# A change to a kernel

A Trainium2 kernel in Tile. Each change is traced through the code before it is run; then its result is given, and at the end why.

## The inputs

From the reference program:

~~~python
D_MODEL = 1024
BATCH = 1
SEQ = 1024
DEPTH = 2
HEAD_DIM = 64
N_HEADS = D_MODEL // HEAD_DIM
INNER = N_HEADS * HEAD_DIM
ROT_DIM = HEAD_DIM // 4
ROPE_THETA = 500000.0
DSWA_GROUPS = ((128, 1), (512, 4), (2048, 16))
N_GROUPS = len(DSWA_GROUPS)
BLOCK = 128
N_MIXERS = 2
EPS = 1e-6
FOX_IN = 4 * INNER + N_HEADS
DSW_IN = 3 * N_GROUPS * INNER + INNER
kernel_name = "fox_dilated_swa_gated_hybrid"
_drawn_inputs = setup_inputs
def setup_inputs(seed: int = 0) -> dict:
    key = jax.random.key(seed)
    ks = jax.random.split(key, 13)
    n_fox = (DEPTH + 1) // N_MIXERS
    n_dsw = DEPTH // N_MIXERS
    f32 = jnp.float32
    x = jax.random.normal(ks[0], (BATCH, SEQ, D_MODEL), f32)
    offset = jax.random.randint(ks[1], (BATCH, 1), 0, 4096, dtype=jnp.int32)
    positions = offset + jnp.arange(SEQ, dtype=jnp.int32)[None, :]
    norm_g = 1.0 + 0.02 * jax.random.normal(ks[2], (DEPTH, D_MODEL), f32)
    fox_w_in = jax.random.normal(ks[3], (n_fox, D_MODEL, FOX_IN), f32) * D_MODEL ** -0.5
    fox_b_f = jax.random.uniform(ks[4], (n_fox, N_HEADS), f32, minval=1.0, maxval=4.0)
    fox_q_norm = 1.0 + 0.02 * jax.random.normal(ks[5], (n_fox, HEAD_DIM), f32)
    fox_k_norm = 1.0 + 0.02 * jax.random.normal(ks[6], (n_fox, HEAD_DIM), f32)
    fox_w_out = jax.random.normal(ks[7], (n_fox, INNER, D_MODEL), f32) * (2 * INNER) ** -0.5
    dsw_w_in = jax.random.normal(ks[8], (n_dsw, D_MODEL, DSW_IN), f32) * D_MODEL ** -0.5
    dsw_q_norm = 1.0 + 0.02 * jax.random.normal(ks[9], (n_dsw, N_GROUPS, HEAD_DIM), f32)
    dsw_k_norm = 1.0 + 0.02 * jax.random.normal(ks[10], (n_dsw, N_GROUPS, HEAD_DIM), f32)
    dsw_w_out = jax.random.normal(ks[11], (n_dsw, INNER, D_MODEL), f32) * (2 * INNER) ** -0.5
    return {"x": x, "positions": positions, "norm_g": norm_g,
            "fox_w_in": fox_w_in, "fox_b_f": fox_b_f, "fox_q_norm": fox_q_norm,
            "fox_k_norm": fox_k_norm, "fox_w_out": fox_w_out,
            "dsw_w_in": dsw_w_in, "dsw_q_norm": dsw_q_norm, "dsw_k_norm": dsw_k_norm,
            "dsw_w_out": dsw_w_out}
def setup_inputs(seed=0):
    import zlib
    import numpy as np
    out = dict(_drawn_inputs(seed))
    spreads = {}
    factors = {'norm_g': 8.0, 'fox_q_norm': 8.0, 'fox_k_norm': 8.0, 'dsw_q_norm': 8.0, 'dsw_k_norm': 8.0}
    for name, (base, spread) in spreads.items():
        noise = np.random.default_rng([zlib.crc32(name.encode()), seed]).standard_normal(out[name].shape)
        drawn = base * np.exp(spread * noise) if base else spread * noise
        out[name] = __import__('jax').numpy.asarray(drawn.astype(out[name].dtype))
    for name, factor in factors.items():
        out[name] = (out[name] * factor).astype(out[name].dtype)
    return out
~~~

## The kernel

This version passes the check below. Parts that the changes do not touch are left out, as marked.

~~~python
import heapq
from contextlib import ExitStack
import numpy as np
import concourse.bass as bass
import concourse.tile as tile
from concourse import mybir
from concourse.masks import make_identity
from concourse._compat import with_exitstack
F32 = mybir.dt.float32
F32R = mybir.dt.float32r
F16 = mybir.dt.float16
BF16 = mybir.dt.bfloat16
I32 = mybir.dt.int32
AF = mybir.ActivationFunctionType
ALU = mybir.AluOpType
AX = mybir.AxisListType
PSUM = bass.MemoryType.PSUM
DRAM = bass.MemoryType.DRAM
P = 128
D = 1024
S = 1024
KT = D // P
NT = S // P
NH = 16
HD = 64
NHP = NH // 2
ROT = HD // 4
NG = 3
EPS = 1e-6
THETA = 500000.0
# ... lines 31 to 36 stand in the diff
    if g == 0:
        return slice(t * P, (t + 1) * P, 1)
    if g == 1:
        z, b = t // 2, t % 2
        return slice(z + 512 * b, z + 512 * b + 4 * 127 + 1, 4)
    return slice(t, t + 8 * 127 + 1, 8)
def tile_cols(g, t):
    if g < 2:
        return slice(t * P, (t + 1) * P, 1)
    a = 2 * P * (t % 4) + t // 4
    return slice(a, a + 2 * 127 + 1, 2)
class Flow:
    def __init__(self):
        self.now = self.seq = 0
        self.heap = []
    def at(self, slot, fn):
        heapq.heappush(self.heap, (slot, self.seq, fn))
        self.seq += 1
# ... lines 55 to 62 left out
def trunk(ctx, tc, ins, out, cfg):
# ... lines 64 to 67 left out
    norm_g, gains, b_f = ins["norm_g"], ins["gains"], ins["b_f"]
    w_fox, w_dsw = ins["w_fox"], ins["w_dsw"]
    w_fgate, w_fo, w_gate, w_do = ([ins[f"{n}{i}"] for i in range(3)] for n in ("w_fgate", "w_fo", "w_gate", "w_do"))
    def pool(name, bufs, space=None):
# ... lines 72 to 74 left out
    const = pool("const", 1)
    w_p = pool("w", 1)
    sb = pool("sb", 2)
    sm = pool("sm", 4)
    ps_pj = pool("ps_pj", 3, PSUM)
    ps_s = pool("ps_s", 3, PSUM)
    ps_o = pool("ps_o", 2, PSUM)
    dram = pool("dram", 1, DRAM)
    flow = Flow()
    layer = {}
    def next_layer(bufs):
# ... lines 86 to 88 left out
        layer["cm"] = tc.tile_pool(name="layer", bufs=1)
        layer["pool"] = layer["cm"].__enter__()
    def lay(shape, dtype, name, tag):
        return layer["pool"].tile(shape, dtype, name=name, tag=tag, bufs=layer["bufs"][tag])
    next_layer(cfg["l1"])
    y_d = dram.tile([S, D], F32, name="y_d")
    x1_d = dram.tile([D, S], F32, name="x1_d")
    xn_d = dram.tile([D, S], F32, name="xn_d")
    xm_d = dram.tile([D, S], F32, name="xm_d")
    c_d = dram.tile([NH, S], F32, name="c_d")
    gs_d = dram.tile([S, D], F32, name="gs_d")
    og_d = dram.tile([2, NHP, S, 132], F32, name="og_d")
    ident = const.tile([P, P], F32, name="ident")
    make_identity(nc, ident)
    band = const.tile([P, 2 * P], F32, name="band")
    nc.gpsimd.memset(band, 0.0)
    nc.gpsimd.affine_select(band, band, [[-1, 2 * P]], ALU.is_ge, NEG, base=P, channel_multiplier=1)
    nc.gpsimd.affine_select(band, band, [[1, 2 * P]], ALU.is_ge, NEG, base=0, channel_multiplier=-1)
    tri = band[:, P:]
    ident_b = const.tile([P, P], BF16, name="ident_b")
# ... lines 109 to 115 stand in the diff
    ek = const.tile([P, 4], F32, name="ek")
    iek = const.tile([P, 4], F32, name="iek")
    def pow2_floor(dst, src):
        nc.vector.tensor_single_scalar(dst.bitcast(I32), src.bitcast(I32), 0x7F800000, ALU.bitwise_and)
    def gain_tables():
        gb = lay([P, 4, 2, HD], F32, name="gb", tag="ga")
        nc.sync.dma_start(gb, gains.partition_broadcast(P))
        nc.vector.scalar_tensor_tensor(gr[:, :, 1], gb[:, :, 0], HD ** -0.5, gb[:, :, 1], ALU.mult, ALU.mult)
        nc.vector.memset(gr[:, :, 0], 1.0)
        nc.vector.tensor_reduce(ek, gb[:, :, 1, :ROT], AX.X, ALU.max, apply_absolute_value=True)
        pow2_floor(ek, ek)
        nc.vector.tensor_scalar(ek, ek, 2.0 ** -60, 2.0 ** 60, ALU.max, ALU.min)
        nc.vector.reciprocal(iek, ek)
# ... lines 129 to 140 left out
    def rotary_tables():
# ... lines 142 to 147 left out
        ang, hi, rnd, acc, tmp = (rt[:, i] for i in range(5))
        lo = ang
# ... lines 150 to 152 left out
        inv = 1.0 / (2.0 * np.pi)
# ... lines 154 to 164 left out
        nc.vector.scalar_tensor_tensor(acc, hi, c3, acc, ALU.mult, ALU.add)
        for src, cc in ((lo, c1), (hi, c2), (hi, c1)):
            nc.vector.tensor_scalar(tmp, src, cc, None, ALU.mult)
# ... lines 168 to 170 left out
        tp = float(np.nextafter(np.float32(2.0 * np.pi), np.float32(0)))
        nc.scalar.activation(sn[:, :, half:], acc, AF.Sin, scale=tp)
        nc.scalar.activation(sn[:, :, :half], acc, AF.Sin, scale=-tp)
        nc.vector.tensor_scalar(acc, acc, 0.25, None, ALU.add)
        wrap(acc)
        nc.scalar.activation(cs[:, :, :half], acc, AF.Sin, scale=tp)
        nc.vector.tensor_copy(cs[:, :, half:], cs[:, :, :half])
        exp_tables()
# ... lines 179 to 184 stand in the diff
    peak = const.tile([P, 2, 3 * NT], F32, name="peak")
    ones_f = sb.tile([P, P], F32, name="ones_f", tag="n2k", bufs=cfg["nb"])
# ... lines 187 to 198 stand in the diff
            ws = ps_s.tile([P, 512], F32, name="ws", tag="s")[:, :n]
# ... lines 200 to 263 stand in the diff
        for k in range(KT):
            for i, (a, j) in enumerate(((xh, 0), (xh, 1), (xl, 0))):
                nc.tensor.matmul(ps[:, :n], a[:, k, cols], w.slab(k, j), start=(k == 0 and i == 0), stop=(k == KT - 1 and i == 2))
            if k % 2:
                flow.tick()
        return ps
    def project_t(h, w, done):
        under["ps"] = None
        n = w.n // P
        todo = []
        for b in range(2):
            ms = [[m] for m in range(n)] if h else [list(range(n))]
            for mm in ms:
                for ks in [range(KT)] if h else [range(4), range(4, KT - 1), range(KT - 1, KT)]:
                    todo.extend((b, m, k) for m in mm for k in ks)
        s0 = flow.now
        ps = {}
        for i, (b, m, k) in enumerate(todo):
            if h == 0:
                assert all((t, (k > 3) + (k > 6)) in turned for t in range(4 * b, 4 * b + 4)), (b, k, turned)
            if k == 0:
                ps[m] = ps_pj.tile([P, 512], F32, name="pj", tag="pj")
            for x, (j, a) in enumerate(((0, yh), (0, yl), (1, yh))):
                nc.tensor.matmul(ps[m], w.slab(k, j)[:, m * P : (m + 1) * P], a[:, k, 512 * b : 512 * (b + 1)], start=(k == 0 and x == 0), stop=(k == KT - 1 and x == 2))
            if k == KT - 1:
                done(b, PARTS[h][0] // P + m, ps[m])
            while (flow.now - s0) * len(todo) < 4 * NT * (i + 1):
                flow.tick()
    def transpose_rows(row, k0, n, t, layer):
        pt = ps_s.tile([P, 512], F32, name="pt", tag="s")
        for j in range(n):
            nc.tensor.transpose(pt[:, j * P : (j + 1) * P], row[:, j * P : (j + 1) * P], ident)
        pv = pt[:, : n * P].rearrange("p (k s) -> p k s", k=n)
        dh = yh[:, k0 : k0 + n, t * P : (t + 1) * P]
        c = sy[:, layer : layer + 1]
        with tc.high_priority(cfg["ph_"]):
            nc.scalar.activation(dh, pv, AF.Copy, scale=c)
            nc.vector.scalar_tensor_tensor(yl[:, k0 : k0 + n, t * P : (t + 1) * P], pv, c, dh, ALU.mult, ALU.subtract)
    def inv_sqrt(y, v, n, a):
        nc.scalar.activation(y, v, AF.Ln)
        nc.scalar.activation(y, y, AF.Exp, scale=-0.5)
# ... lines 305 to 324 stand in the diff
    def y_scale_end(layer):
        c = sy[:, layer : layer + 1]
        nc.vector.tensor_mul(c, c, low[:, layer : layer + 1])
    def heads_begin():
# ... lines 329 to 335 stand in the diff
            ps[:, : 4 * HD].rearrange("p (a b d) -> p a b d", a=2, b=2),
            gr[:, gi].unsqueeze(2).broadcast_to([P, 2, 2, HD]),
        )
        nc.scalar.activation(sq[:, t % 2], ps[:, : 4 * HD], AF.Square)
        if t % 2:
# ... lines 341 to 348 stand in the diff
        nc.vector.tensor_reduce(w["ss"], sq.rearrange("p i (b d) -> p i b d", d=HD), AX.X, ALU.add)
        v = w["v"] = sm.tile([P, 2, 4], F32, name="rs_v", tag="rs_v4")
        nc.vector.tensor_scalar(v, w["ss"], 1.0 / HD, eps, ALU.mult, ALU.add)
    def heads_pair(gi, t, hd):
        u, sq, w = hd
        if gi > 0:
            half = ROT // 2
            ti = (gi - 1) * NT + t
            c = cs[:, ti : ti + 2].unsqueeze(2)
            s = sn[:, ti : ti + 2].unsqueeze(2)
            ra = sm.tile([P, 2, 4, ROT], F32, name="ra", tag="ra", bufs=2)
            rb = sm.tile([P, 2, 4, ROT], F32, name="rb", tag="rb", bufs=2)
            nc.gpsimd.tensor_mul(ra, u[:, :, :, :ROT], c.broadcast_to([P, 2, 4, ROT]))
# ... lines 362 to 367 left out
        nc.scalar.activation(r, r, AF.Exp, scale=-0.5)
# ... lines 369 to 376 left out
        def turn():
            qk_t = lay([P, 12, P], F16, name="qk_t", tag="qk_t")
# ... lines 379 to 389 left out
    def scores(s, qk, i, e, keys, more):
        c0 = 0
        for kk, j, cnt in keys:
            for h, blk in enumerate((2 + e, 4 + e)):
                nc.tensor.matmul(
                    s[:, c0 : c0 + cnt * P].rearrange("p (c s) -> p c s", c=cnt),
                    qk[:, i, blk],
                    kk[:, j : j + cnt, e],
                    start=(h == 0),
                    stop=(h == 1 and not more),
# ... lines 400 to 412 stand in the diff
                pg = project(w, tile_cols(0, t))
                if w.n > n:
                    after(t, pg[:, n : w.n], w.inv)
                ps = pg[:, :n]
                e = sb.tile([P, n], F32, name="ge", tag="n2k", bufs=cfg["nb"])
                nc.vector.tensor_scalar(e, ps, w.inv, -44.0, ALU.mult, ALU.max)
                nc.scalar.activation(e, e, AF.Exp, scale=-1.0)
                nc.scalar.activation(e, e, AF.Ln, bias=1.0)
                nc.scalar.activation(e, e, AF.Exp, scale=-1.0)
# ... lines 422 to 429 stand in the diff
        for p, acc in exps:
            nc.scalar.activation(p, p, AF.Exp, bias=acc, scale=-1.0)
        for e, cols, p, pool_l in splits:
            if cfg["ph"]:
                nc.scalar.copy(ph[:, e, 0, cols], p)
            else:
                nc.vector.tensor_copy(ph[:, e, 0, cols], p)
            (nc.gpsimd if pool_l else nc.vector).tensor_sub(ph[:, e, 1, cols], p, ph[:, e, 0, cols])
        nc.sync.dma_start_transpose(pt, ph.rearrange("p e a k -> p (e a k)"))
        return pt.rearrange("p (e a k) s -> p e a k s", a=2, e=ne)
    def pv(o, e, blocks, vt):
        n = len(blocks)
        for b, (hi, lo, j) in enumerate(blocks):
            nc.tensor.matmul(o[:, e, :], hi, vt[:, j, e, HD:], start=(b == 0), stop=False, skip_group_check=True)
            nc.tensor.matmul(o[:, e, :HD], hi, vt[:, j, e, :HD], start=False, stop=False, skip_group_check=True)
            nc.tensor.matmul(o[:, e, :], lo, vt[:, j, e, HD:], start=False, stop=(b == n - 1), skip_group_check=True)
    exp_tables()
    gt = const.tile([P, KT], F32, name="gt")
    gt2 = const.tile([P, KT], F32, name="gt2")
# ... lines 449 to 456 stand in the diff
            nc.sync.dma_start(xts[t, h].rearrange("p (k s) -> p k s", k=4), ins["xt"][t, :, 4 * h : 4 * h + 4, :])
    def load_row(t):
        xrs[t] = lay([P, D], F32, name="xrow", tag="ptt")
        nc.sync.dma_start(xrs[t], x[t * P : (t + 1) * P, :])
    def row_factor(t):
        xr = xrs.pop(t)
        v = sm.tile([P, 4], F32, name="nv", tag="nv")
        nc.scalar.activation(xr, xr, AF.Square, accum_out=v[:, 1:2])
        nc.vector.tensor_scalar(v[:, 0:1], v[:, 1:2], 1.0 / D, EPS, ALU.mult, ALU.add)
# ... lines 466 to 523 stand in the diff
    bfb = const.tile([P, NH], F32, name="bfb")
    nc.sync.dma_start(bfb, b_f.partition_broadcast(P))
    zt = lay([P, NT, NH], F32, name="zt", tag="p")
    def forget_logits(t, ps, inv):
        nc.vector.scalar_tensor_tensor(zt[:, t], ps, inv, bfb, ALU.mult, ALU.add)
        if t < NT - 1:
            return
        a = lay([P, NT, NH], F32, name="fa", tag="p")
        nc.vector.scalar_tensor_tensor(a, zt, -1.0, zt, ALU.mult, ALU.max)
        nc.scalar.activation(a, a, AF.Exp, scale=-1.0)
        nc.scalar.activation(a, a, AF.Ln, bias=1.0)
        nc.vector.tensor_scalar(zt, zt, -1.0, 0.0, ALU.mult, ALU.max)
# ... lines 536 to 556 left out
    def load_bc(hp, h, es=(0, 1)):
# ... lines 558 to 560 left out
    def fox_tile(hp, t, kts, vt, sl):
# ... lines 562 to 568 left out
        ps = {0: [], 1: []}
        def score(e, c):
            a, b = pieces[c]
            if e == 0 and c == 0:
                gs = st["gs"] = lay([P, P], F32, name="gsf", tag="gsl")
# ... lines 574 to 592 left out
            pl = (cfg["pl"] & 1, cfg["pl"] >> 1 & 1)
            if c < len(pieces) - 1 or both and e == 0:
                return
            if both:
# ... lines 597 to 601 left out
                pt = p_transpose(2, nk, exps, splits)
                for i in range(2):
                    ptl[i] = [(pt[:, i, 0, j], pt[:, i, 1, j], j) for j in range(t + 1)]
            else:
                exps = [(p, accs[e]) for p in ps[e]]
                splits = [(0, slice(*pieces[i]), ps[e][i], pl[i]) for i in range(2)]
                pt = p_transpose(1, nk, exps, splits)
# ... lines 609 to 621 left out
                nc.vector.scalar_tensor_tensor(y[:, e * HD : (e + 1) * HD], o[:, e, :HD], rec[:, e : e + 1], st["gs"][:, e * HD : (e + 1) * HD], ALU.mult, ALU.mult)
# ... lines 623 to 627 left out
        for e in range(2):
            for c in range(len(pieces)):
                urgent(lambda e=e, c=c: score(e, c), "ps", sl + ts[e * len(pieces) + c])
            urgent(lambda e=e: values(e), "pv", sl + LP + tv[e])
    def turn_y(t, g, slots):
        for h, (n, (s0, s1)) in enumerate(zip((4, 3), slots)):
            def load(h=h, n=n, s1=s1):
                yt = lay([P, 512], F32, name="yt", tag="ga")
                nc.sync.dma_start(yt[:, : n * P], y_d[tile_rows(g, t), 512 * h : 512 * h + n * P])
                def go():
                    transpose_rows(yt, 4 * h, n, t, g)
                    turned.add((t, h))
                flow.at(s1, go)
            flow.at(s0, load)
    def turn_last(y, t, s, layer):
        def go():
# ... lines 644 to 654 stand in the diff
            flow.at(s0 + 8, lambda: y_scale(0))
        if hp == NHP - 1:
            y_scale_end(0)
        for h, e, slot in cfg["bc"]:
# ... lines 659 to 670 stand in the diff
                    flow.at(flow.now + (6 if hp < NHP - 1 else 4), lambda turn=turn, kts=kts: kts.append(turn()))
                for i in range(2):
                    tt = t - 1 + i
                    fox_tile(hp, tt, kts, vt, s0 + (cfg["due"][tt] if hp < NHP - 1 else 4 * tt + 18))
# ... lines 675 to 681 stand in the diff
    def grown(b, m, ps):
        xr = sb.tile([P, 512], F32, name="xr", tag="n2k", bufs=cfg["nb"])
        nc.sync.dma_start(xr, ins["xp"][m, b])
        xv = xr.rearrange("p (z s) -> p z s", z=4)
        nc.vector.scalar_tensor_tensor(xv, ps.rearrange("p (s z) -> p z s", z=4), w.inv, xv, ALU.mult, ALU.add)
        nc.sync.dma_start(halves(x1_d, m, b), xv)
        xg = lay([P, 512], F32, name="xg", tag="p")
        nc.scalar.activation(xg, xr, AF.Copy, scale=gt2[:, m : m + 1])
        nc.sync.dma_start(halves(xn_d, m, b), xg.rearrange("p (z s) -> p z s", z=4))
        if m == 0:
            nc.scalar.activation(acc[:, b], xr, AF.Square)
        else:
            sq = lay([P, 512], F32, name="nsq", tag="p")
# ... lines 695 to 701 left out
    def factors(b):
# ... lines 703 to 705 left out
        y = fac2[b] = lay([P, 512], F32, name="fy", tag="qk_t")
        nc.vector.tensor_scalar(v, so, 1.0 / D, EPS, ALU.mult, ALU.add)
        inv_sqrt(y, v, 1, a)
    def take(b, m):
        xs = lay([P, 2, 512], F32, name="xs", tag="ptt")
        for i in range(2):
            nc.sync.dma_start(xs[:, i].rearrange("p (z s) -> p z s", z=4), halves(xn_d, m + i, b))
        def split(i):
            nc.vector.tensor_mul(xs[:, i], xs[:, i], fac2[b])
            xv = xs[:, i].rearrange("p (z s) -> p z s", z=4)
            dh, dl = (a[:, m + i, 512 * b : 512 * (b + 1)].rearrange("p (s z) -> p z s", z=4) for a in (xh, xl))
            nc.scalar.copy(dh, xv)
            (nc.gpsimd if i else nc.vector).tensor_sub(dl, xv, dh)
# ... lines 719 to 725 stand in the diff
        if h == 2:
            for b, (loads, t0) in enumerate((((14, 15, 18, 21), 23), ((30, 31, 34, 37), 39))):
                for m in range(0, KT, 2):
                    def get(b=b, m=m, s1=s0 + t0 + m):
                        split = take(b, m)
                        for i in range(2):
# ... lines 732 to 743 stand in the diff
            odd_keys()
    masks = {}
    def odd_keys():
        par_i = lay([P, P], I32, name="par_i", tag="gsl")
        nc.gpsimd.iota(par_i, [[1, P]], base=P, channel_multiplier=-1)
        nc.vector.tensor_single_scalar(par_i, par_i, 1, ALU.bitwise_and)
        par = lay([P, P], F32, name="par", tag="par")
# ... lines 751 to 757 stand in the diff
        look, at = [], [0]
        for i in range(2):
            b = ((t0 + i), i, 0)[g]
            look.append([t0 + i - 1, t0 + i] if b > 0 else [t0 + i])
            at.append(at[i] + 2 * len(look[i]) * P)
        n = at[2]
        st = {}
        def score():
            st["p"] = lay([P, n], F32, name="p", tag="p")
            st["dst"] = get()
            ss = [ps_s.tile([P, 512], F32, name="s2", tag="s") for e in range(2)]
# ... lines 769 to 773 left out
            for i in range(2):
                acc = st["dst"][:, i, :, 65]
                nb = len(look[i])
# ... lines 777 to 782 left out
            ph = lay([P, 2, n], F16, name="ph", tag="ph")
            pt = st["pt"] = lay([P, 2, n // P, P], F16, name="ptt", tag="ptt")
# ... lines 785 to 787 left out
        def values():
            pt, dst = st["pt"], st["dst"]
            ob = ps_o.tile([P, 512], F32, name="ob", tag="o")
            o = ob[:, : N2 * (HD + 1)].rearrange("p (i e d) -> p i e d", i=2, e=2)
            for i in range(2):
                nb = len(look[i])
# ... lines 794 to 832 left out
    def load_cmb(hp, t, cmb):
        assert all((hp, g, i) in written for g, i in [(0, i) for i in range(NT)] + [(2, t // 2), (2, t // 2 + 4)])
        cmb[1] = lay([P, CB, P], F32, name="gsd", tag="gsl")
        for gg in range(2):
            nc.sync.dma_start(
                cmb[0][:, 1 + gg].rearrange("p t e d -> p t (e d)"),
                pair_rows(og_d[gg, hp], t),
            )
        nc.sync.dma_start(cmb[1], pair_rows(gs_d[:, hp * P : (hp + 1) * P], t))
    def reload_x(t):
        for h in range(2):
            xt = lay([P, 4, P], F32, name="x2", tag="ga")
            nc.sync.dma_start(xt, xm_d.rearrange("(h k p) c -> h p k c", k=4, p=P)[h, :, :, t * P : (t + 1) * P])
            def split(h=h, xt=xt):
                dh = xh[:, 4 * h : 4 * h + 4, t * P : (t + 1) * P]
                nc.scalar.copy(dh, xt)
# ... lines 849 to 860 stand in the diff
                reload_x(t)
            ps = project(w, tile_cols(g, t))
# ... lines 863 to 869 stand in the diff
            with tc.high_priority(cfg["ph_"]):
                qks = [qks[-1], heads_pair(g + 1, t0, hd)()]
            if g != 1:
                def done(og, ob, g=g, hp=hp, t0=t0):
                    nc.scalar.copy(og[:, :, :, : HD + 1], ob[:, : N2 * (HD + 1)].rearrange("p (i e d) -> p i e d", i=2, e=2))
                    rows = og_d[g // 2, hp].rearrange("(i p) d -> i p d" if g == 0 else "(p i) d -> i p d", p=P)
                    nc.sync.dma_start(rows[t0 : t0 + 2].rearrange("i p d -> p i d"), og.rearrange("p i e d -> p i (e d)"))
                    written.update(((hp, g, t0), (hp, g, t0 + 1)))
                dsw_pair(g, t0, qks, vt, done, lambda: lay([P, 2, 2, 66], F32, name="og", tag="og"), LSD, LPD)
            else:
                cmb = {}
                def get(cmb=cmb):
                    cmb[0] = lay([P, 3, CB, 2, 66], F32, name="cmb", tag="cmb")
                    return cmb[0][:, 0]
                def done(dst, ob, hp=hp, t=t, cmb=cmb):
                    if hp == NHP - 1:
                        combine(hp, t, cmb, ob)
                    else:
                        flow.at(flow.now + 1, lambda: combine(hp, t, cmb, ob))
                dsw_pair(g, t0, qks, vt, done, get, LSD, LPD)
                flow.at(flow.now + LSD + 2, lambda hp=hp, t0=t0, cmb=cmb: load_cmb(hp, t0, cmb))
                flow.at(flow.now + LSD + LPD - 5, lambda cmb=cmb: weigh(cmb))
# ... lines 892 to 898 stand in the diff
        nc.sync.dma_start(xr, x1_d[m * P : (m + 1) * P, c])
# ... lines 900 to 911 stand in the diff
    wi = a["fox_w_in"][0]
    wd = a["dsw_w_in"][0]
    def parts(w):
        w = w.reshape(KT, P, D).transpose(1, 0, 2)
        return [c(w[:, :, c0 : c0 + n]) for c0, n in PARTS]
    r = {}
    r["x"] = c(a["x"][0])
    ps = a["positions"][0]
    cols = [ps[tile_rows(g, t)] for g in range(3) for t in range(NT)]
    r["xt"] = c(r["x"].reshape(NT, P, KT, P).transpose(0, 3, 2, 1))
    r["xp"] = c(r["x"].reshape(2, P, 4, KT, P).transpose(3, 0, 4, 2, 1).reshape(KT, 2, P, 512))
    for i, nm in enumerate(("norm_gt", "norm_gt2")):
        r[nm] = c(a["norm_g"][i].reshape(KT, P).T)
# ... lines 925 to 938 left out
def kernel(**inputs):
# ... lines 940 to 944 left out
    for name, arr in arrays.items():
        feed[f"in_{name}"] = arr
        ins[name] = nc.dram_tensor(f"in_{name}", arr.shape, mybir.dt.from_np(arr.dtype), kind="ExternalInput").ap()
# ... lines 948 to 952 left out
~~~

## The check

Each version is built for the chip and then run in the instruction-level simulator with its race detector on. The run must end, and the outputs must be finite and agree with the reference within bounds. A version can fail by a data race, a semaphore race, a deadlock, NaN or inf, wrong values, a read of memory that it has not written, or a refusal by the build. The simulator fills memory that was never written with NaN and refuses most reads of bytes that still belong to an earlier tile. Tile gives a tile its slot at its first write; tiles of one tag take their slots in the order in which the code first writes them, while other ready work may be reordered; a deadlock over slots is found when the kernel is built.

## Change 1, to the kernel above

~~~diff
--- before.py
+++ after.py
@@ -31,6 +31,7 @@
 NEG = -1.0e30
 BIG = 3.0e38
 CB = 2
+VS = 2.0 ** -15
 PARTS = ((0, 384), (384, 256), (640, 384))
 N2 = 2 * CB
 def tile_rows(g, t):
@@ -109,7 +110,8 @@
     nc.vector.tensor_copy(ident_b, ident)
     tri_b = const.tile([P, P], BF16, name="tri_b")
     nc.vector.tensor_copy(tri_b, tri)
-    xh, xl, yh, yl = (const.tile([P, KT, S], F16, name=n) for n in ("xh", "xl", "yh", "yl"))
+    xh, xl = (const.tile([P, KT, S], F16, name=n) for n in ("xh", "xl"))
+    yh, yl = xh, xl
     gr = const.tile([P, 4, 2, HD], F32, name="gr")
     sg = const.tile([P, 4], F32, name="sg")
     isg = const.tile([P, 4], F32, name="isg")
@@ -179,6 +181,7 @@
     def exp_tables():
         tc.keep_in_program_order(nc.scalar.preload_act_table_set("natural_log_exp_and_others"))
     sx = const.tile([P, 2], F32, name="sx")
+    isx = const.tile([P, 2], F32, name="isx")
     sy = const.tile([P, 2], F32, name="sy")
     low = const.tile([P, 2], F32, name="low")
     nc.vector.memset(low, 2.0 ** 60)
@@ -187,12 +190,13 @@
     nc.vector.memset(ones_f, 1.0)
     ones = const.tile([P, P], F32R, name="ones")
     nc.vector.tensor_copy(ones, ones_f)
-    def root_floor(e, q, lo, hi):
-        nc.vector.tensor_scalar(e, q, 1, 0x7FC00000, ALU.logical_shift_right, ALU.bitwise_and)
+    def root_floor(q):
+        e = q.bitcast(I32)
+        nc.vector.tensor_scalar(e, e, 1, 0x7FC00000, ALU.logical_shift_right, ALU.bitwise_and)
         nc.vector.tensor_scalar(e, e, float(127 << 22), None, ALU.add)
         nc.vector.tensor_single_scalar(e, e, 0x7F800000, ALU.bitwise_and)
-        nc.vector.tensor_scalar(e, e, float((127 + lo) << 23), float((127 + hi) << 23), ALU.max, ALU.min)
-    def spread_sums(src, n):
+        return e
+    def spread_sums(src, n, lo, hi):
         if under.get("ps") is not None:
             ws = under["ps"][:, 384 : 384 + n]
         else:
@@ -200,64 +204,77 @@
         nc.tensor.matmul(ws, ones.bitcast(src.dtype), src, start=True, stop=True)
         v1 = sm.tile([P, 1], F32, name="v1", tag="v1")
         nc.vector.tensor_reduce(v1, ws, AX.X, ALU.add)
+        nc.vector.tensor_scalar(v1, v1, lo, hi, ALU.max, ALU.min)
         return v1
     under = {}
     turned = set()
     class Weights:
-        def __init__(self, src, n, layer, kind):
-            self.src, self.n, self.layer, self.kind = src, n, layer, kind
+        def __init__(self, src, layer, kind):
+            self.src, self.n, self.layer, self.kind = src, src.shape[2], layer, kind
             self.raw, self.pairs = {}, {}
-            self.vm = sm.tile([P, KT // 2], F32, name="vm", tag="vm")
-            self.vm2 = sm.tile([P, KT // 2], F32R, name="vm2", tag="vm2")
         def load(self, i):
-            self.raw[i] = w_p.tile([P, 2, 384], F32, name="raw", tag="raw", bufs=4)
+            self.raw[i] = w_p.tile([P, 2, 384], F32, name="raw", tag="raw", bufs=cfg["rbufs"])
             nc.sync.dma_start(self.raw[i][:, :, : self.n], self.src[:, 2 * i : 2 * i + 2, :])
         def bound(self, i):
-            nc.vector.tensor_reduce(self.vm[:, i : i + 1], self.raw[i][:, :, : self.n], AX.XY, ALU.max, apply_absolute_value=True)
+            if not hasattr(self, "vm"):
+                self.vm = sm.tile([P, KT // 2], F32, name="vm", tag="vm")
+                self.vm2 = sm.tile([P, KT // 2], F32R, name="vm2", tag="vm2")
+            raw = self.raw[i][:, :, : self.n]
+            if i % 2:
+                jk = sb.tile([P, 2, self.n], F16, name="jk", tag="jk", bufs=1)
+                nc.scalar.activation(jk, raw, AF.Square, accum_out=self.vm[:, i : i + 1])
+            else:
+                nc.vector.tensor_reduce(self.vm[:, i : i + 1], raw, AX.XY, ALU.max, apply_absolute_value=True)
             if i == KT // 2 - 1:
-                nc.vector.tensor_mul(self.vm2, self.vm, self.vm)
+                v = [a.rearrange("p (a b) -> p a b", b=2) for a in (self.vm, self.vm2)]
+                nc.scalar.activation(v[1][:, :, 0], v[0][:, :, 0], AF.Square)
+                nc.scalar.copy(v[1][:, :, 1], v[0][:, :, 1])
         def scale(self):
-            v1 = spread_sums(self.vm2, KT // 2)
-            e = v1.bitcast(I32)
-            root_floor(e, e, -16, 40)
-            f = self.f = sm.tile([P, 6], F32, name="ws_f", tag="ws_f")
-            sw, t2, inv = (f[:, i : i + 1] for i in range(3))
-            self.sw, self.inv = sw, inv
-            nc.vector.tensor_scalar(sw.bitcast(I32), e, -1.0, float(268 << 23), ALU.mult, ALU.add)
-            by = sy if self.kind == "out" else sx
-            nc.vector.tensor_mul(t2, sw, by[:, self.layer : self.layer + 1])
-            nc.vector.reciprocal(inv, t2)
+            e = root_floor(spread_sums(self.vm2, KT // 2, 2.0 ** -40, 2.0 ** 60))
+            f = self.f = sm.tile([P, 5], F32, name="ws_f", tag="ws_f")
+            self.sw, t2, self.inv = (f[:, i : i + 1] for i in range(3))
+            by, ly = sy if self.kind == "out" else sx, slice(self.layer, self.layer + 1)
+            nc.vector.tensor_scalar(self.sw.bitcast(I32), e, -1.0, float(268 << 23), ALU.mult, ALU.add)
+            if self.kind == "qkv":
+                nc.vector.tensor_scalar(t2, self.sw, by[:, ly], 2.0, ALU.mult, ALU.max)
+                nc.vector.tensor_scalar(self.sw, t2, 2.0 ** 30, isx[:, ly], ALU.min, ALU.mult)
+                nc.vector.tensor_scalar(t2, t2, 2.0 ** 30, None, ALU.min)
+                self.t2, self.eps = t2, f[:, 3:4]
+                nc.scalar.activation(self.eps, t2, AF.Square, scale=EPS ** 0.5)
+                nc.vector.tensor_tensor(low[:, ly], low[:, ly], self.sw, ALU.min)
+            else:
+                nc.vector.tensor_mul(t2, self.sw, by[:, ly])
             if self.kind != "qkv":
-                return
-            self.eps, self.col, self.vs = (f[:, i : i + 1] for i in range(3, 6))
-            nc.vector.scalar_tensor_tensor(self.eps, t2, EPS, t2, ALU.mult, ALU.mult)
-            nc.vector.tensor_scalar(self.col, t2, 2.0 ** -15, 2.0 ** -14, ALU.mult, ALU.max)
-            nc.vector.tensor_scalar(self.col, self.col, 2.0 ** 15, None, ALU.min)
-            nc.vector.tensor_mul(self.vs, self.col, inv)
-            lw = low[:, self.layer : self.layer + 1]
-            nc.vector.tensor_tensor(lw, lw, sw, ALU.min)
+                nc.vector.reciprocal(self.inv, t2)
         def split(self, i, own=False):
             raw, n = self.raw[i][:, :, : self.n], self.n
             w = self.pairs[i] = w_p.tile([P, 2, 2, 384], F16, name="w", tag="w", bufs=cfg["wbufs"])
-            if own or (cfg["wl"][self.layer] >> i) & 1:
+            if own or i != cfg["wpool"]:
                 nc.scalar.activation(w[:, 0, :, :n], raw, AF.Copy, scale=self.sw)
                 nc.vector.scalar_tensor_tensor(w[:, 1, :, :n], raw, self.sw, w[:, 0, :, :n], ALU.mult, ALU.subtract)
             else:
-                nc.gpsimd.tensor_scalar(raw, raw, self.sw, None, ALU.mult)
+                nc.gpsimd.tensor_scalar(raw, raw, self.sw, 1.0, ALU.mult, ALU.mult)
                 nc.scalar.copy(w[:, 0, :, :n], raw)
                 nc.gpsimd.tensor_sub(w[:, 1, :, :n], raw, w[:, 0, :, :n])
         def slab(self, k, j):
             return self.pairs[k // 2][:, j, k % 2, : self.n]
-        def ahead(self):
-            s0 = flow.now
-            for i in range(KT // 2):
-                flow.at(s0 + cfg["wload"][i], lambda i=i: self.load(i))
-                flow.at(s0 + cfg["wbound"][i], lambda i=i: self.bound(i))
-                flow.at(s0 + cfg["wsplit"][i], lambda i=i: self.split(i))
-            flow.at(s0 + cfg["wscale"], self.scale)
-            return self
-    def part(src, i, layer, kind):
-        return Weights(src[i], src[i].shape[2], layer, kind)
+    order = [(hp, 0) for hp in range(NHP)] + [(hp, g) for hp in range(NHP) for g in (2, 1)]
+    blocks = [Weights(a, 0, "gate") for a in w_fgate] + [Weights(w_fox[hp], 0, "qkv") for hp in range(NHP)]
+    blocks += [Weights(a, 0, "out") for a in w_fo] + [Weights(a, 1, "gate") for a in w_gate]
+    blocks += [Weights(w_dsw[g, hp], 1, "qkv") for hp, g in order] + [Weights(a, 1, "out") for a in w_do]
+    upto = [0]
+    def next_block():
+        i, s0 = upto[0], flow.now
+        upto[0] += 1
+        for j in range(KT // 2):
+            if i + 2 < len(blocks):
+                flow.at(s0 + cfg["wload"][j], lambda j=j: blocks[i + 2].load(j))
+            if i + 1 < len(blocks):
+                flow.at(s0 + cfg["wbound"][j], lambda j=j: blocks[i + 1].bound(j))
+                flow.at(s0 + cfg["wsplit"][j], lambda j=j: blocks[i + 1].split(j))
+        if i + 1 < len(blocks):
+            flow.at(s0 + cfg["wscale"], blocks[i + 1].scale)
+        return blocks[i]
     def project(w, cols):
         n = w.n
         ps = under["ps"] = ps_pj.tile([P, 512], F32, name="pj", tag="pj")
@@ -305,20 +322,25 @@
         nc.vector.tensor_mul(a, y, y)
         nc.vector.scalar_tensor_tensor(a, a, -0.5, v, ALU.mult, ALU.mult)
         nc.vector.scalar_tensor_tensor(y, a, 1.5, y, ALU.add, ALU.mult)
-    def load_gbc(layer):
-        gbc = lay([P, D], F32, name="gbc", tag="ph")
-        nc.sync.dma_start(gbc, norm_g[layer].partition_broadcast(P))
-        gm = sm.tile([P, 1], F32, name="gm", tag="gm")
-        nc.vector.tensor_reduce(gm, gbc, AX.X, ALU.max, apply_absolute_value=True)
-        pow2_floor(gm, gm)
-        nc.vector.tensor_scalar(gm, gm, 2.0 ** -40, 2.0 ** 40, ALU.max, ALU.min)
-        nc.vector.tensor_scalar(sx[:, layer : layer + 1].bitcast(I32), gm.bitcast(I32), -1.0, float(263 << 23), ALU.mult, ALU.add)
+    def gain_scale(layer, g):
+        gm = sm.tile([P, 2], F32, name="gm", tag="gm")
+        nc.vector.tensor_reduce(gm[:, 0:1], g, AX.X, ALU.max, apply_absolute_value=True)
+        pt = ps_s.tile([P, 512], F32, name="pg", tag="s")
+        nc.tensor.transpose(pt[:1, :P], gm[:, 0:1], ident)
+        nc.vector.tensor_reduce(gm[:1, 1:2], pt[:1, :P], AX.X, ALU.max)
+        nc.tensor.matmul(pt[:, P : P + 1], ones[:1].bitcast(F32), gm[:1, 1:2], start=True, stop=True)
+        gs = sm.tile([P, 1], F32, name="gs", tag="gs")
+        nc.vector.tensor_scalar(gs, pt[:, P : P + 1], 2.0 ** -12, 2.0 ** 20, ALU.max, ALU.min)
+        pow2_floor(gs, gs)
+        ly = slice(layer, layer + 1)
+        nc.vector.tensor_scalar(sx[:, ly].bitcast(I32), gs.bitcast(I32), -1.0, float(263 << 23), ALU.mult, ALU.add)
+        nc.vector.tensor_scalar(isx[:, ly], gs, 2.0 ** -9, None, ALU.mult)
+        nc.vector.tensor_scalar(g, g, sx[:, ly], None, ALU.mult)
     def y_scale(layer):
         g = sm.tile([P, 2], F32, name="yg", tag="yg")
         nc.vector.tensor_reduce(g[:, 0:1], peak[:, layer], AX.X, ALU.max)
         nc.vector.tensor_mul(g[:, 1:2], g[:, 0:1], g[:, 0:1])
-        e = spread_sums(g[:, 1:2], 1).bitcast(I32)
-        root_floor(e, e, -30, 60)
+        e = root_floor(spread_sums(g[:, 1:2], 1, 2.0 ** -60, 2.0 ** 100))
         c = sy[:, layer : layer + 1]
         nc.vector.tensor_scalar(c.bitcast(I32), e, -1.0, float((2 * 127 - 17) << 23), ALU.mult, ALU.add)
         nc.vector.tensor_mul(c, c, sx[:, layer : layer + 1])
@@ -329,7 +351,7 @@
         u = sb.tile([P, 2, 4, HD], F32, name="u", tag="u", bufs=cfg["ub"])
         sq = sb.tile([P, 2, 4 * HD], F32, name="sq", tag="sq", bufs=cfg["qb"])
         return u, sq, {}
-    def heads_tile(ps, gi, t, hd, vt, vs, eps):
+    def heads_tile(ps, gi, t, hd, vt, eps):
         u, sq = hd[:2]
         nc.vector.tensor_mul(
             u[:, t % 2].rearrange("p (a b) d -> p a b d", a=2),
@@ -341,8 +363,8 @@
             with tc.high_priority(cfg["ph_"]):
                 heads_sums(ps, eps, hd)
         pv = ps[:, 256:384].rearrange("p (e d) -> p e d", e=2)
-        nc.scalar.activation(vt[:, t, :, HD : 2 * HD], pv, AF.Copy, scale=vs)
-        nc.vector.scalar_tensor_tensor(vt[:, t, :, :HD], pv, vs, vt[:, t, :, HD : 2 * HD], ALU.mult, ALU.subtract)
+        nc.scalar.activation(vt[:, t, :, HD : 2 * HD], pv, AF.Copy, scale=VS)
+        nc.vector.scalar_tensor_tensor(vt[:, t, :, :HD], pv, VS, vt[:, t, :, HD : 2 * HD], ALU.mult, ALU.subtract)
     def heads_sums(ps, eps, hd):
         sq, w = hd[1:]
         w["ss"], w["a"], w["y"] = (ps[:, 384 + 8 * i : 392 + 8 * i].rearrange("p (i b) -> p i b", i=2) for i in range(3))
@@ -400,13 +422,13 @@
                     skip_group_check=True,
                 )
             c0 += cnt * P
-    def v_tile(vs):
+    def v_tile(t2):
         vt = lay([P, NT, 2, 129], F16, name="vt", tag="vt")
-        nc.scalar.activation(vt[:, :, :, 128], vs.unsqueeze(2).broadcast_to([P, NT, 2]), AF.Copy)
+        nc.scalar.activation(vt[:, :, :, 128], t2.unsqueeze(2).broadcast_to([P, NT, 2]), AF.Copy, scale=VS)
         return vt
-    def gates(src, w, nxt, layer, before=None, after=None):
+    def gates(layer, before=None, after=None):
         for h, (c0, n) in enumerate(PARTS):
-            w2 = part(src, h + 1, layer, "gate").ahead() if h < 2 else nxt().ahead()
+            w = next_block()
             for t in range(NT):
                 if h == 0 and before is not None:
                     before(t)
@@ -422,8 +444,6 @@
                 nc.vector.scalar_tensor_tensor(e, e, w.inv, ps, ALU.mult, ALU.mult)
                 nc.vector.tensor_reduce(peak[:, layer, h * NT + t : h * NT + t + 1], e, AX.X, ALU.max, apply_absolute_value=True)
                 nc.sync.dma_start(gs_d[t * P : (t + 1) * P, c0 : c0 + n], e)
-            w = w2
-        return w
     def p_transpose(ne, nk, exps, splits):
         ph = lay([P, ne, 2, nk], F16, name="ph", tag="ph")
         pt = lay([P, ne * 2 * nk // P, P], F16, name="ptt", tag="ptt")
@@ -449,8 +469,7 @@
     xts, xrs, fac = {}, {}, {}
     def second_gains():
         nc.sync.dma_start(gt2, ins["norm_gt2"])
-        load_gbc(1)
-        nc.vector.tensor_scalar(gt2, gt2, sx[:, 1:2], None, ALU.mult)
+        gain_scale(1, gt2)
     def load_xt(t):
         for h in range(2):
             xts[t, h] = lay([P, 512], F32, name=f"xt{h}", tag="ga")
@@ -466,58 +485,72 @@
         inv_sqrt(v[:, 3:4], v[:, 0:1], 1, v[:, 2:3])
         dg = fac[t] = sm.tile([P, P], F32, name="dg", tag="dg", bufs=2)
         nc.vector.tensor_scalar(dg, ident, v[:, 3:4], None, ALU.mult)
-    def gain_xt(t, h, own=False):
-        xv = xts[t, h].rearrange("p (k s) -> p k s", k=4)
-        (nc.vector if own else nc.gpsimd).tensor_mul(xv, xv, gt[:, 4 * h : 4 * h + 4].unsqueeze(2).broadcast_to([P, 4, P]))
-    def split_xt(t):
+    def spread_factor(t):
         nb = ps_s.tile([P, 512], F32, name="nb", tag="s")
         nc.tensor.matmul(nb[:, :P], ones.bitcast(F32), fac.pop(t), start=True, stop=True)
+        return nb[:, :P]
+    def column_factor(t):
+        sq = lay([P, D], F32, name="xsq", tag="ptt")
+        nb = ps_s.tile([P, 512], F32, name="nb", tag="s")
+        for h in range(2):
+            nc.scalar.activation(sq[:, 512 * h : 512 * (h + 1)], xts[t, h], AF.Square)
+            for k in range(4 * h, 4 * h + 4):
+                nc.tensor.matmul(nb[:, :P], ones.bitcast(F32), sq[:, k * P : (k + 1) * P], start=(k == 0), stop=(k == KT - 1))
+        v, a, y = (nb[:, i * P : (i + 1) * P] for i in (1, 2, 3))
+        r = sm.tile([P, P], F32, name="dg", tag="dg", bufs=2)
+        nc.vector.tensor_scalar(v, nb[:, :P], 1.0 / D, EPS, ALU.mult, ALU.add)
+        nc.scalar.activation(r, v, AF.Ln)
+        nc.scalar.activation(r, r, AF.Exp, scale=-0.5)
+        nc.scalar.activation(a, r, AF.Square)
+        c = sm.tile([P, P], F32, name="cf", tag="dg", bufs=2)
+        nc.vector.tensor_copy(c, v)
+        nc.vector.scalar_tensor_tensor(a, a, -0.5, c, ALU.mult, ALU.mult)
+        nc.vector.scalar_tensor_tensor(y, a, 1.5, r, ALU.add, ALU.mult)
+        return y
+    def gain_xt(t, own=False):
+        for h in range(2):
+            xv = xts[t, h].rearrange("p (k s) -> p k s", k=4)
+            (nc.vector if own else nc.gpsimd).tensor_mul(xv, xv, gt[:, 4 * h : 4 * h + 4].unsqueeze(2).broadcast_to([P, 4, P]))
+    def split_xt(t, nb):
         for h in range(2):
             xv = xts.pop((t, h)).rearrange("p (k s) -> p k s", k=4)
-            nc.vector.tensor_mul(xv, xv, nb[:, :P].unsqueeze(1).broadcast_to([P, 4, P]))
+            nc.vector.tensor_mul(xv, xv, nb.unsqueeze(1).broadcast_to([P, 4, P]))
             dh = xh[:, 4 * h : 4 * h + 4, t * P : (t + 1) * P]
             nc.scalar.copy(dh, xv)
             (nc.gpsimd if t > 1 and h else nc.vector).tensor_sub(xl[:, 4 * h : 4 * h + 4, t * P : (t + 1) * P], xv, dh)
-    w = part(w_fgate, 0, 0, "gate")
-    load_row(0)
+    w = blocks[0]
+    load_xt(0)
     nc.sync.dma_start(gt, ins["norm_gt"])
-    load_xt(0)
-    w.load(0)
-    w.load(1)
-    load_gbc(0)
-    w.load(2)
-    w.load(3)
-    load_row(1)
+    for i in range(KT // 2):
+        w.load(i)
     load_xt(1)
     load_row(2)
     load_xt(2)
-    row_factor(0)
-    nc.vector.tensor_scalar(gt, gt, sx[:, 0:1], None, ALU.mult)
-    for h in range(2):
-        gain_xt(0, h)
+    gain_scale(0, gt)
+    nb = column_factor(0)
+    gain_xt(0)
+    split_xt(0, nb)
     for i in range(KT // 2):
         w.bound(i)
     w.scale()
-    split_xt(0)
     for i in range(KT // 2):
         w.split(i, True)
-    row_factor(1)
-    for h in range(2):
-        gain_xt(1, h)
-    split_xt(1)
+    for i in range(KT // 2):
+        blocks[1].load(i)
+    nb = column_factor(1)
+    gain_xt(1)
+    split_xt(1, nb)
     row_factor(2)
-    for h in range(2):
-        gain_xt(2, h)
+    gain_xt(2)
     def x_ready(t):
         if t + 3 < NT:
             load_row(t + 3)
             load_xt(t + 3)
         if t + 2 < NT:
-            split_xt(t + 2)
+            split_xt(t + 2, spread_factor(t + 2))
         if t + 3 < NT:
             row_factor(t + 3)
-            for h in range(2):
-                gain_xt(t + 3, h)
+            gain_xt(t + 3)
         if t == 0:
             flow.at(36, second_gains)
             flow.at(40, gain_tables)
@@ -644,11 +677,9 @@
             transpose_rows(y, KT - 1, 1, t, layer)
             turned.add((t, 2))
         flow.at(s, go)
-    def fox_weights(hp):
-        return Weights(w_fox[hp], 384, 0, "qkv")
-    w = gates(w_fgate, w, lambda: fox_weights(0), 0, x_ready, forget_logits)
+    gates(0, x_ready, forget_logits)
     for hp in range(NHP):
-        w2 = (fox_weights(hp + 1) if hp + 1 < NHP else part(w_fo, 0, 0, "out")).ahead()
+        w = next_block()
         s0 = flow.now
         if hp == 0:
             load_bc(0, 0)
@@ -659,12 +690,12 @@
             if hp + 1 - h < NHP:
                 flow.at(s0 + slot, lambda n=hp + 1 - h, h=h, e=e: load_bc(n, h, (e,)))
         kts = []
-        vt = v_tile(w.col)
+        vt = v_tile(w.t2)
         for t in range(NT):
             ps = project(w, tile_cols(0, t))
             if t % 2 == 0:
                 hd = heads_begin()
-            heads_tile(ps, 0, t, hd, vt, w.vs, w.eps)
+            heads_tile(ps, 0, t, hd, vt, w.eps)
             if t % 2:
                 with tc.high_priority(cfg["ph_"]):
                     turn = heads_pair(0, t - 1, hd)
@@ -675,7 +706,6 @@
             if hp == NHP - 1:
                 a = max(flow.now + 1, s0 + cfg["due"][t] - 4 * NT + cfg["lpf"] + 9)
                 turn_y(t, 0, [(flow.now + 1, flow.now + 8), (a, a + 7)])
-        w = w2
     acc = lay([P, 2, 512], F32, name="sacc", tag="vt")
     def halves(d, m, b):
         return d.rearrange("(m p) (z b s) -> m b p z s", p=P, z=4, b=2)[m, b]
@@ -719,7 +749,7 @@
             nc.sync.dma_start(halves(xm_d, m + i, b), xv)
         return split
     for h in range(len(PARTS)):
-        w2 = (part(w_fo, h + 1, 0, "out") if h < 2 else part(w_gate, 0, 1, "gate")).ahead()
+        w = next_block()
         s0 = flow.now
         if h == 1:
             rotary_tables()
@@ -732,12 +762,7 @@
                             flow.at(s1 + i, lambda i=i: split(i))
                     flow.at(s0 + loads[m // 2], get)
         project_t(h, w, grown)
-        w = w2
     turned.clear()
-    order = [(hp, 0) for hp in range(NHP)] + [(hp, g) for hp in range(NHP) for g in (2, 1)]
-    def dsw_weights(ci):
-        hp, g = order[ci]
-        return Weights(w_dsw[g, hp], 384, 1, "qkv")
     def switch(t):
         if t == NT - 1:
             next_layer(cfg["l2"])
@@ -751,7 +776,7 @@
         nc.vector.tensor_scalar(par, par_i, NEG, None, ALU.mult)
         nc.gpsimd.affine_select(par, par, [[-1, P]], ALU.is_ge, NEG, base=0, channel_multiplier=1)
         masks[2] = par
-    w = gates(w_gate, w, lambda: dsw_weights(0), 1, switch)
+    gates(1, switch)
     written = set()
     def dsw_pair(g, t0, qks, vt, done, get, LSD, LPD):
         mask = masks.get(g)
@@ -849,12 +874,12 @@
                 nc.vector.tensor_sub(xl[:, 4 * h : 4 * h + 4, t * P : (t + 1) * P], xt, dh)
             flow.at(flow.now + 5 + h, split)
     for ci, (hp, g) in enumerate(order):
-        w2 = (dsw_weights(ci + 1) if ci + 1 < len(order) else part(w_do, 0, 1, "out")).ahead()
+        w = next_block()
         if ci == 0:
             flow.at(flow.now + 8, lambda: y_scale(1))
         if ci == len(order) - 1:
             y_scale_end(1)
-        vt = v_tile(w.col)
+        vt = v_tile(w.t2)
         qks = [None]
         for t in range(NT):
             if ci == NHP - 1:
@@ -863,7 +888,7 @@
             LSD, LPD = cfg["lsd"][max(0, ci - len(order) + 3)]
             if t % 2 == 0:
                 hd = heads_begin()
-            heads_tile(ps, g + 1, t, hd, vt, w.vs, w.eps)
+            heads_tile(ps, g + 1, t, hd, vt, w.eps)
             if t % 2 == 0:
                 continue
             t0 = t - 1
@@ -892,7 +917,6 @@
                 if hp == NHP - 1:
                     for i in range(2):
                         turn_y(t0 + i, 1, [(flow.now + a + 2 * i, flow.now + b + 2 * i) for a, b in cfg["ty2"]])
-        w = w2
     def finished(b, m, ps):
         xr = sb.tile([P, 512], F32, name="xr", tag="n2k", bufs=cfg["nb"])
         c = slice(512 * b, 512 * (b + 1))
@@ -900,12 +924,10 @@
         nc.vector.scalar_tensor_tensor(xr, ps, w.inv, xr, ALU.mult, ALU.add)
         nc.sync.dma_start(out[m * P : (m + 1) * P, c], xr)
     for h in range(len(PARTS)):
-        w2 = part(w_do, h + 1, 1, "out").ahead() if h < 2 else None
-        project_t(h, w, finished)
-        w = w2
+        project_t(h, next_block(), finished)
     flow.drain()
     layer["cm"].__exit__(None, None, None)
-CFG = dict(pin=1, bc=((1, 0, 26), (1, 1, 28), (0, 0, 38), (0, 1, 46)), wl=(0xA, 0xA), ps=0, pv=100, ph_=100, ph=1, wbufs=8, pl=3, um=3, lpf=8, lsd=((16, 16), (16, 14), (14, 11)), ty2=((0, 4), (1, 5)), hb=1, ub=2, qb=1, nb=3, fox=(((0, 0, 2, 2), (2, 4)), ((0, 0), (4, 4))), due=(29, 33, 39, 45, 35, 41, 49, 57), l1=dict(ga=7, ptt=3, ph=2, p=4, qk_t=6, vt=3, gsl=3), l2=dict(ga=4, cmb=3, ptt=3, ph=2, p=2, qk_t=3, og=3, vt=3, gsl=3, par=1), wload=(2, 4, 6, 9), wbound=(8, 10, 12, 15), wscale=20, wsplit=(21, 23, 25, 27))
+CFG = dict(pin=1, bc=((1, 0, 26), (1, 1, 28), (0, 0, 38), (0, 1, 46)), wpool=3, rbufs=8, ps=0, pv=100, ph_=100, ph=1, wbufs=8, pl=3, um=3, lpf=8, lsd=((16, 16), (16, 14), (14, 11)), ty2=((0, 4), (1, 5)), hb=1, ub=2, qb=1, nb=3, fox=(((0, 0, 2, 2), (2, 4)), ((0, 0), (4, 4))), due=(29, 33, 39, 45, 35, 41, 49, 57), l1=dict(ga=7, ptt=3, ph=2, p=4, qk_t=6, vt=3, gsl=3), l2=dict(ga=4, cmb=3, ptt=3, ph=2, p=2, qk_t=3, og=3, vt=3, gsl=3, par=1), wload=(18, 20, 22, 24), wbound=(0, 1, 3, 4), wscale=8, wsplit=(10, 16, 22, 12))
 def host_layout(inputs):
     a = {k: np.asarray(v) for k, v in inputs.items()}
     c = np.ascontiguousarray
~~~

### Trace

**Step 1. Hunks in order.**
- Constant `VS = 2.0 ** -15` is added.
- `yh, yl = xh, xl`: two [P, 8, 1024] F16 buffers become aliases.
- `isx` [P, 2] is added. `root_floor` works in place, and `spread_sums` clamps.
- `Weights`: `vm`/`vm2` are made in `bound`, odd slabs use a Square with `accum_out` into tag `jk`, `ws_f` shrinks to 5 columns, and qkv gets `t2` and `eps`. `split` changes its engine choice.
- `blocks` and `next_block` replace `part`, `ahead` and the `w2` hand-over.
- `gain_scale` replaces `load_gbc`; `heads_tile` and `v_tile` use `VS` and `w.t2`.
- `gates` loses its weight arguments.
- `column_factor`, `gain_xt`, `split_xt` and the start-up order change.
- The hp, output, dsw and final loops take weights from `next_block`; several `w = w2` lines go.
- `CFG`: `rbufs=8`, `wpool=3`, new load, bound, scale and split slots.

**Step 2. Does the alias overwrite x columns still to be read in layer 0?**
`turn_y(t, 0, ...)` is called when hp is 7, after `project(w, tile_cols(0, t))`, and its first slot is `flow.now + 1`. `tile_cols(0, t)` is columns 128t to 128t+127, and `transpose_rows` writes `t * P : (t + 1) * P`, the same columns. For t = 0 the last x read of columns 0..127 is already written in the code; t = 3 and t = 7 go alike. Tile orders the write after those reads, because it tracks write-after-read through the tile's access history. Closed.

**Step 3. Does `take` overwrite y that `project_t` still reads?**
At h = 2 there are 3 · 8 · 2 = 48 items over 32 ticks. Items 0..23 read b = 0 and end at tick 16. The b = 0 splits start at slot 23, and the b = 1 splits at slot 39, after tick 32. They write `512 * b : 512 * (b + 1)`, so no y column is lost early. In layer 1 the last block is (7, 1), `tile_cols(1, t)` is again columns of t, and `turn_y(t0 + i, 1, ...)` follows both projections. Closed.

**Step 4. Do weight loads, splits and slots line up?**
Start-up loads `blocks[0]` and `blocks[1]`: 8 `raw` tiles in 8 slots. At i = 0, `blocks[2].load` runs at slots 18..24, reusing slots whose splits came before. `blocks[1]` is bound at 0, 1, 3, 4, scaled at 8, and split at 10, 12, 16, 22. Each phase has 32 ticks. `w` has 8 slots: block i holds 4, and block i+1 reuses those of block i-1, already consumed. At i = 20 the pattern is identical. At the last block both bounds tests are false. The ring does not cycle on itself.

**Step 5. Can the scale's matmul clear an open group?**
`spread_sums` writes `under["ps"][:, 384 : 384 + n]` with `start=True`. The Trainium skill (PSUM) says that clears the bank's written bits over the quadrants touched, so a later accumulating matmul of an open group would overwrite. Slot 8 is a multiple of 4, as the old 20 was. `project` ticks after k = 1, 3, 5, 7, so with a phase start at a multiple of 4 the eighth tick follows k = 7 of the second tile, whose group has stopped. `Flow.tick` itself is left out. No fault follows from the printed lines.

**Step 6. Are the new operands legal and written?**
In `column_factor`, `scalar_tensor_tensor(a, a, -0.5, c, ...)` has `a` in PSUM and `c` in SBUF; the next takes `a` and SBUF `r`. `v` was copied to `c` to avoid two PSUM inputs. Tag `dg` has 2 slots for `r` and `c`; both finish before tile 1's `r`. `gain_scale` transposes [P, 1] into `pt[:1, :P]`, reduces it to `gm[:1, 1:2]`, then spreads it with a K = 1 matmul; everything read was written. `vm` columns 0..3 are each written before index 3 squares and copies them. Space: two 16 KiB buffers go, about 12 KiB of `raw` and 1.5 KiB of `jk` come. Fine.

**Step 7. Do the qkv numbers agree?**
`sx` is 2^(9-g) and `isx` is 2^(g-9), exact inverses. `t2` is held in [2, 2^30], so `t2 * VS` lies in [2^-14, 2^15], within F16. The value columns carry `t2` times `VS` as well, so the ratio holds. `low` takes the minimum of `sw` before `y_scale_end`. Closed.

**Step 8. Who writes `inv`, and which block reads it?**
`self.sw, t2, self.inv = (f[:, i : i + 1] for i in range(3))` gives every block an `inv` view of column 2. The only write is `nc.vector.reciprocal(self.inv, t2)` under `if self.kind != "qkv"`. For qkv, columns 0, 1 and 3 are written; 2 never is.
Readers: `gates` uses its own local `w`, a gate block. `grown` uses the trunk's `w`, rebound by `w = next_block()` in its loop to an out block. `finished` uses `w.inv` too.

**Step 9. What is `w` in the final loop?**
The old loop called `project_t(h, w, finished)` and then set `w = w2`. The new one is `project_t(h, next_block(), finished)`. The parameter `w` inside `project_t` is local to it; `finished` closes over the trunk's `w`. Its last binding is `w = next_block()` in the dsw loop at ci = 23, block index 3 + 8 + 3 + 3 + 23 = 40, which is `Weights(w_dsw[1, 7], 1, "qkv")`. No printed line between rebinds it.
At h = 0, b = 0, m = 0, k = 7, `done` runs `nc.vector.scalar_tensor_tensor(xr, ps, w.inv, xr, ALU.mult, ALU.add)` with `w.inv` as column 2 of block 40's `ws_f`. The attribute exists, so Python raises nothing.

**Step 10. What is in those bytes?**
`ws_f` lies in `sm` with 4 slots. With round-robin slots, block 40 shares a slot with 36, 32 and back to 16, the last `w_gate` block, which did write column 2. So the bytes hold an earlier tile's reciprocal, or fresh fill if the slot fell otherwise. Either way the current tile never wrote them, and the read occurs on every schedule.

**Step 11. Weighing.**
The aliasing, the riskiest-looking edit, closes by column order. The one fault is the stale closure: all output tiles would be scaled by an unwritten column of a qkv block. The simulator refuses such a read before wrong values could reach the comparison. The forecast is a read of memory not written by its tile, first met in the first `finished`.

Verdict before the run: it reads memory that it has not written, or goes out of bounds (chance of passing: 4 in 100).

### Result

The version read memory that it had not written, or went out of bounds.

~~~text
RuntimeError: Attempt to read data for sbuf tensor ws_f_23668 (id: 2918) accessed memory that's potentially conflicting with
  - ws_f_10274 (line 234, id: 1348)
~~~

## Trying a fix

Step 9 found it: `finished` reads `w.inv` of block 40. ws_f_23668 (id 2918) is that tile; ws_f_10274 (id 1348), with line 234 its own, likely is step 10's block 16. The repair must bind the trunk's `w` to each output block.

~~~diff
--- before.py
+++ after.py
@@ -925,5 +925,6 @@
         nc.sync.dma_start(out[m * P : (m + 1) * P, c], xr)
     for h in range(len(PARTS)):
-        project_t(h, next_block(), finished)
+        w = next_block()
+        project_t(h, w, finished)
     flow.drain()
     layer["cm"].__exit__(None, None, None)
~~~

`finished` now reads the `inv` of blocks 41 to 43, whose kind is "out", so `reciprocal` wrote column 2. `grown` already has this form, and the gate loop uses its own `w`. No tile or slot is added; four `ws_f` slots cover the current block and the next. What remains is a value error or race in the output that the refused read hid, which looks less likely than a pass. Chance of passing: 88 in 100.

The patched version passed the check.

The run confirms that binding `w` to each output block ends the refused read and that the outputs then agree with the reference. It does not settle which block owned the older bytes, which the cause marks as likely. The patched version was not run on a chip. The patch cures the fault and gives up no part of the change. No other printed callback needs it: `grown` and `gates` already bind their own block.

## Why change 1 failed

The simulator's rule decides the case: it refuses most reads of bytes that still belong to an earlier tile, and it refused this one of `w.inv`. It comes from the check. That a "qkv" block never writes its `inv` comes from the code.

Before the change, `w = w2` kept the trunk's `w` current for `finished`, and `reciprocal(inv, t2)` ran for every kind.

A chip would be harmed too (not run): the output tiles would be scaled by a factor that is not their own block's.

The trace in hindsight. The trace's forecast was right, and steps 8 and 9 decided it.

Step 10 left open whether the bytes were an earlier tile's or fresh fill; the message settles it as an earlier `ws_f`, though not which block's. Step 5 rested on the left-out `Flow.tick`, as it said. The patched version's pass supports the closings of steps 2 to 7, in the simulator only, and showed no second fault behind the first.

To carry over. When a loop that rebinds a variable is shortened to pass the new object straight into a call, check every callback that closes over that variable. Then check whether the object it still names ever writes the field the callback reads. If it does, the read need not be refused, but the value is still the wrong object's.
